# A change to a kernel

A Trainium2 kernel in raw Bass. Each change is traced through the code before it is run; then its result is given, and at the end why.

## The inputs

From the reference program:

~~~python
D_MODEL = 1024
BATCH = 1
SEQ = 256
DEPTH = 2
PL_DIM = 256
N_EVEN = (DEPTH + 1) // 2
N_ODD = DEPTH // 2
CONV_A_WIDTH = D_MODEL
CONV_A_KERNEL = 3
GDN_HEADS = 8
GDN_HEAD_DIM = 128
GDN_WIDTH = GDN_HEADS * GDN_HEAD_DIM
GDN_CONV_KERNEL = 4
GDN_CHUNK = 64
HGRN_HEAD_DIM = 128
HGRN_WIDTH = 2 * D_MODEL
HGRN_HEADS = HGRN_WIDTH // HGRN_HEAD_DIM
HGRN_CHUNK = 32
EVEN_IN = 4 * CONV_A_WIDTH + 4 * GDN_WIDTH + 2 * GDN_HEADS
EVEN_MIX = CONV_A_WIDTH + GDN_WIDTH
ODD_IN = 4 * HGRN_WIDTH
ODD_MIX = HGRN_WIDTH
DEEPNORM_ALPHA = (2.0 * DEPTH) ** 0.25
DEEPNORM_BETA = (8.0 * DEPTH) ** -0.25
NORM_EPS = 1e-5
DEPTH_2 = 1
N_MIXERS = 3
RMS_EPS = 1e-6
BLOCK = 128
NEG = -1e30
SWA_HEAD_DIM = 64
SWA_HEADS = D_MODEL // SWA_HEAD_DIM
SWA_KV_HEADS = SWA_HEADS // 8
SWA_GROUP = SWA_HEADS // SWA_KV_HEADS
WINDOW = 128
SB_HEAD_DIM = 64
SB_HEADS = D_MODEL // SB_HEAD_DIM
RET_QK_DIM = 256
RET_HEADS = D_MODEL // RET_QK_DIM
RET_V_DIM = 2 * RET_QK_DIM
D_FF = 4 * D_MODEL
def setup_inputs(seed=0):
    out = dict(first_inputs(seed))
    for name, value in second_inputs(seed + 1).items():
        if name != "x":
            out[name + "_2"] = value
    return out
def setup_inputs(seed=0):
    import zlib
    import numpy as np
    out = dict(_drawn_inputs(seed))
    spreads = {}
    factors = {'gdn_norm_g': 8.0,
     'lower_bounds': 8.0,
     'hgrn_norm_g': 8.0,
     'attn_norm_2': 6.432,
     'mlp_norm_2': 9.416,
     'final_norm_2': 8.113,
     'swa_sinks_2': 8.0}
    for name, (base, spread) in spreads.items():
        noise = np.random.default_rng([zlib.crc32(name.encode()), seed]).standard_normal(out[name].shape)
        drawn = base * np.exp(spread * noise) if base else spread * noise
        out[name] = __import__('jax').numpy.asarray(drawn.astype(out[name].dtype))
    for name, factor in factors.items():
        out[name] = (out[name] * factor).astype(out[name].dtype)
    return out
~~~

## The kernel

This version passes the check below. Parts that the changes do not touch are left out, as marked.

~~~python
from contextlib import ExitStack
import concourse.bass as bass
from concourse import mybir
F32 = mybir.dt.float32
F32R = mybir.dt.float32r
I32 = mybir.dt.int32
ALU = mybir.AluOpType
ACT = mybir.ActivationFunctionType
AX_X = mybir.AxisListType.X
P = 128
T = 256
NT = T // P
D = 1024
KT = D // P
COLS = 512
RAWK = 4
SPLK = 2
NRAW = 6
# ... lines 19 to 23 left out
AD = 64
# ... lines 25 to 30 left out
C_ID, C_UPTO, C_AFTER, C_ONES = 0, P, 2 * P, 3 * P
# ... lines 32 to 39 left out
GD_PARTS = ("gd_k", "gd_q", "gd_v", "gd_z")
GD_COLUMNS = {"gd_q": 0, "gd_k": 1, "gd_v": 2, "gd_z": 3}
HG_PARTS = ("hg_f", "hg_q", "hg_v", "hg_z")
HG_COLUMNS = {"hg_q": 0, "hg_f": 1, "hg_v": 2, "hg_z": 3}
SKEW = 10
# ... lines 45 to 47 left out
FIRST_OUT = FIRST_YA + 4 * KT
GD_STEPS = FIRST_OUT + SKEW
def load_list():
    def chunks(name, first, n):
        return [(name, first + i, 0, half) for i in range(n) for half in range(2)]
    def out_projection(name):
        first = [(name, c, 0, half) for c in range(2) for half in range(2)]
        return first + [(name, c, 1, half) for half in range(2) for c in range(2)]
    out = [(name, pair, 0, 0) for pair in range(GH // 2) for name in GD_PARTS]
    out += chunks("hcbz", 0, KT) + out_projection("out_even")
# ... lines 58 to 64 left out
LOADS = load_list()
SPLITS = 2 * len(LOADS)
FIRST_SPLIT = {}
# ... lines 68 to 78 left out
GROUPS = [("x_t", 0), ("x_t", 1)] + [(name, p) for p in range(GH // 2) for name in ("gd_kq", "gd_vz")] + [("hcbz", j) for j in range(KT)]
# ... lines 80 to 103 left out
LG = 3 * P + 2
OUT = ("out_even", "out_odd")
def part_count(layer, first, second):
    return 4 * layer + 2 * first + second + 1
def build(nc, a, consts, out):
    with ExitStack() as ctx:
        def sem(name):
            return ctx.enter_context(nc.semaphore(name))
        def sb(name, shape, dt=F32, stack=ctx):
            return stack.enter_context(nc.sbuf_tensor(name, shape, dt))
        raw = sb("raw", [P, NRAW, SPLK * COLS])
        whi = sb("whi", [P, NSPL, SPLK * COLS], F32R)
        wlo = sb("wlo", [P, NSPL, SPLK * COLS], F32R)
# ... lines 117 to 120 left out
        xtok = sb("xtok", [P, NT, D])
        x_hi = sb("x_hi", [P, KT, T], F32R)
        x_lo = sb("x_lo", [P, KT, T], F32R)
        ya_hi = sb("ya_hi", [P, KT, T], F32R)
        ya_lo = sb("ya_lo", [P, KT, T], F32R)
# ... lines 126 to 133 left out
        ident = con[:, C_ID:C_ID + P]
        upto = con[:, C_UPTO:C_UPTO + P]
        after = con[:, C_AFTER:C_AFTER + P]
# ... lines 137 to 142 left out
        with ExitStack() as ph:
# ... lines 144 to 148 left out
            tail_w = sb("tail_w", [P, KT, 16], stack=ph)
            tail_hi = sb("tail_hi", [P, KT, 16], F32R, stack=ph)
            tail_lo = sb("tail_lo", [P, KT, 16], F32R, stack=ph)
# ... lines 152 to 178 left out
        zt = sb("zt", [P, NT, D])
        gb = sb("gb", [P, 2, D])
        eg = sb("eg", [P, 2, COLS])
# ... lines 182 to 188 left out
        with ExitStack() as ph:
            qa = sb("qa", [P, KT, T], stack=ph)
# ... lines 191 to 211 left out
        x_loaded = [sem("x_loaded0"), sem("x_loaded1")]
        consts_loaded = sem("consts_loaded")
        stacks_loaded = sem("stacks_loaded")
        tail_loaded = sem("tail_loaded")
# ... lines 216 to 254 left out
        ya_hi_done = sem("ya_hi_done")
        ya_ready = sem("ya_ready")
        gdn_gates = sem("gdn_gates")
        gdn_products = sem("gdn_products")
        gdn_vector = sem("gdn_vector")
        gdn_exp = sem("gdn_exp")
        gdn_squares = sem("gdn_squares")
        gdn_level = sem("gdn_level")
        gdn_both = sem("gdn_both")
        gdn_rstd = sem("gdn_rstd")
        gdn_hi = sem("gdn_hi")
        gdn_ready = sem("gdn_ready")
        r_done = sem("r_done")
        mean_done = sem("mean_done")
        rstd_done = sem("rstd_done")
        row_spread = sem("row_spread")
        out_half = sem("out_half")
        ln_mean = sem("ln_mean")
        ln_rstd = sem("ln_rstd")
        ln_done = sem("ln_done")
        ln_turned = sem("ln_turned")
        ln_hi = sem("ln_hi")
        ln_ready = sem("ln_ready")
        gate_half = sem("gate_half")
        x2_turned = sem("x2_turned")
        x2_gained = sem("x2_gained")
        x2_hi = sem("x2_hi")
        x2_ready = sem("x2_ready")
        gate_tanh = sem("gate_tanh")
        x2_done = sem("x2_done")
        lb_diff = sem("lb_diff")
        lb_exp = sem("lb_exp")
        lb_done = sem("lb_done")
        hg_act = sem("hg_act")
        hg_decay = sem("hg_decay")
        hg_q = sem("hg_q")
        hg_v = sem("hg_v")
        hg_z = sem("hg_z")
        hg_ranked = sem("hg_ranked")
        hg_moved = sem("hg_moved")
        hg_level_mm = sem("hg_level_mm")
        hg_picked = sem("hg_picked")
        hg_cross_mm = sem("hg_cross_mm")
        hg_cross = sem("hg_cross")
        hg_o = sem("hg_o")
        hg_sq = sem("hg_sq")
        hg_sum = sem("hg_sum")
        hg_rs = sem("hg_rs")
        hg_yg = sem("hg_yg")
        hg_y = sem("hg_y")
        hg_hi = sem("hg_hi")
        hg_ready = sem("hg_ready")
        att_in = sem("att_in")
        att_neg = sem("att_neg")
        att_exp = sem("att_exp")
        att_t = sem("att_t")
        att_pt = sem("att_pt")
        att_sink = sem("att_sink")
        o_half = sem("o_half")
        mlp_turned = sem("mlp_turned")
        mlp_gained = sem("mlp_gained")
        mlp_hi = sem("mlp_hi")
        mlp_ready = sem("mlp_ready")
        att_scale = sem("att_scale")
        att_root = sem("att_root")
        att_o = sem("att_o")
        att_hi = sem("att_hi")
        att_ready = sem("att_ready")
        relu_done = sem("relu_done")
        a_hi_done = sem("a_hi_done")
        a_ready = sem("a_ready")
        final_done = sem("final_done")
        vec_chain, act_chain = sem("vec_chain"), sem("act_chain")
        def pair_of(name, i):
            return DB[PAIR[(name, i)]]
        def unit_slot(u):
            return raw[:, u % NRAW, :]
        def weights(c, part):
            name, i, g, half = c
            k0 = (g * KT + half * RAWK + part * SPLK) * P
            def rows(w, n=SPLK):
                return w[k0:k0 + n * P, :].rearrange("(k p) c -> p k c", p=P)
            def wide(w):
# ... lines 338 to 346 stand in the diff
            if name == "pl":
                return a["w_pl"][i][part * P:(part + 1) * P, :].rearrange("(k p) c -> p k c", p=P)
            tensor, layer, col = {"out_even": ("w_out_even", 0, i), "out_odd": ("w_out_odd", 0, i), "gate": ("w_pl_gate", i // 2, i % 2),
                                  "q_att": ("swa_w_qkv_2", 0, i), "o_att": ("swa_w_o_2", 0, i),
                                  "up": ("mlp_w_up_2", 0, i), "down": ("mlp_w_down_2", 0, i)}[name]
            w = a[tensor][layer]
            return rows(w[:, col * COLS:(col + 1) * COLS])
        ready_at = []
        total = [0] * NRAW
        for u in range(SPLITS):
            total[u % NRAW] += 16 * {"kv_att": 6, "hcbz": 2}.get(LOADS[u // 2][0], 1)
            ready_at.append(total[u % NRAW])
        def score_block(t, head, b):
            return lg[:, t % 3, LG * head + (P + 1) * b:LG * head + (P + 1) * b + P]
        def ranked(p, n):
            if n == 3:
                return q0[:, p % 2, :].rearrange("p (m b c) -> p m b c", b=2, c=64)
            return hw[:, n % 2, :].rearrange("p (m c r) -> p m c r", c=4, r=4 ** n)[:, :, 0:2, :]
        block = ctx.enter_context(nc.Block())
        @block.sync
        def _(sp):
            def load_x(c):
                cols = slice(c * COLS, (c + 1) * COLS)
                for i in range(NT):
                    sp.dma_start(xtok[:, i, cols], a["x"][0, i * P:(i + 1) * P, cols]).then_inc(x_loaded[c], 16)
            load_x(0)
            for u in range(SPLITS):
                c, part, slot = LOADS[u // 2], u % 2, u % NRAW
                if u == 1:
                    load_x(1)
                if u == NRAW:
                    for row, name in ((CONV_A, "conv_a_w"), (LB, "lower_bounds"), (LNG, "ln_g"), (LNB, "ln_b"), (ATTN, "attn_norm_2"),
                                      (MLPN, "mlp_norm_2"), (GDNG, "gdn_norm_g"), (HGRNG, "hgrn_norm_g")):
                        src = a[name][0] if name == "conv_a_w" else a[name]
                        src = src.rearrange("k (t p) -> (k t) p", p=P)
                        sp.dma_start(GAF[row:row + src.shape[0], 1, 0:P], src).then_inc(stacks_loaded, 16)
                if u >= NRAW:
                    sp.wait_ge(lo_done, u - NRAW + 1)
                dst = raw[:, slot, :]
                if c[0] == "kv_att":
                    k0 = (c[3] * RAWK + part * SPLK) * P
                    w = a["swa_w_qkv_2"][0][k0:k0 + SPLK * P, AH * AD:AH * AD + 2 * P]
                    w = w.rearrange("(k p) c -> p k c", p=P)
                    d = dst.rearrange("p (k c) -> p k c", k=SPLK)
                    for j in range(4):
                        sp.dma_start(d[:, :, j * AD:(j + 1) * AD], w[:, :, (j // 2) * AD:(j // 2 + 1) * AD]).then_inc(raw_ready[slot], 16)
                    for r in range(2):
                        sp.dma_start(d[:, :, (2 + r) * P:(3 + r) * P], w[:, :, P:2 * P]).then_inc(raw_ready[slot], 16)
                elif c[0] == "hcbz":
                    d, w = dst.rearrange("p (k s c) -> p k s c", k=SPLK, s=4), weights(c, part)
                    for k in range(SPLK):
                        sp.dma_start(d[:, k], w[:, k]).then_inc(raw_ready[slot], 16)
                else:
                    w = weights(c, part)
                    sp.dma_start(dst.rearrange("p (k c) -> p k c", k=w.shape[1]), w).then_inc(raw_ready[slot], 16)
            for i in range(NT):
                sp.wait_ge(final_done, 2 * i + 1)
                sp.dma_start(out[0, i * P:(i + 1) * P, 0:COLS], zt[:, i, 0:COLS]).then_inc(stored, 16)
        @block.gpsimd
        def _(pool):
            def scales(t):
                pool.wait_ge(att_root, t + 1)
                for first, n in ((0, 2), (2, 1)):
                    o = bass.AP(lg, (t % 3) * 2 * LG + first * (P + 1), [[3 * 2 * LG, P], [LG, 2], [P + 1, n], [1, P]])
                    scale = rsum[:, t % 2, first:first + 2].unsqueeze(2).unsqueeze(3).broadcast_to([P, 2, n, P])
                    ins = pool.tensor_tensor(o, o, scale, ALU.mult)
                ins.then_inc(att_scale, 1)
            for u in range(SPLITS):
                pool.wait_ge(hi_done, u + 1)
                if u >= NSPL:
                    pool.wait_ge(split_used, u - NSPL + 1)
                slot, half = u % NSPL, SPLK * COLS // 2
                first = half if u < FIRST_SPLIT[("up", 0, 0)] else 0
                if first:
                    pool.tensor_tensor(wlo[:, slot, 0:half], unit_slot(u)[:, 0:half], whi[:, slot, 0:half].bitcast(F32), ALU.subtract)
                pool.tensor_tensor(wlo[:, slot, first:2 * half], unit_slot(u)[:, first:2 * half], whi[:, slot, first:2 * half].bitcast(F32),
                                   ALU.subtract).then_inc(lo_done, 1)
                beside = u - FIRST_SPLIT[("q_att", 1, 0)] - AHEAD
                for t in {1: (0,), 2: (1,), 3: (2, 3, 4), 4: (5, 6), 5: (7,)}.get(beside, ()):
                    scales(t)
        @block.tensor
        def _(pe):
            at = {"unit": 0}
            def group_start(name, i):
                if BEFORE[(name, i)] > 0:
                    pe.wait_ge(pair_free[PAIR[(name, i)]], BEFORE[(name, i)])
            def three(out_, lw, rw, start, stop, l_cols=None):
                (lh, ll), (rh, rl_) = lw, rw
                pe.matmul(out_, lh, rh, start=start, stop=False, skip_group_check=True)
                pe.matmul(out_, lh, rl_, start=False, stop=False, skip_group_check=True)
                return pe.matmul(out_, ll, rh, start=False, stop=stop, skip_group_check=True)
            def unit_ready(u=None):
                if u is None:
                    u = at["unit"]
                    at["unit"] += 1
                pe.wait_ge(lo_done, u + 1)
                slot = u % NSPL
                return (whi[:, slot, :].rearrange("p (k c) -> p k c", k=SPLK), wlo[:, slot, :].rearrange("p (k c) -> p k c", k=SPLK))
            def feature_unit(name, i, q, xh, xl, tiles=4):
                if q == 0:
                    group_start(name, i)
                wh, wl = unit_ready()
                bank = pair_of(name, i)
                for kk in range(SPLK):
                    k = q * SPLK + kk
                    for t in range(tiles):
                        cols = slice(t * P, (t + 1) * P)
                        last = three(bank[t // 2][:, (t % 2) * T:(t % 2 + 1) * T], (wh[:, kk, cols], wl[:, kk, cols]),
                                     (xh[:, k, :], xl[:, k, :]), start=(k == 0 and t % 2 == 0), stop=(k == KT - 1))
                return last
            def token_unit(name, i, q, xh, xl, start, stop):
                wh, wl = unit_ready()
                bank = pair_of(name, i)
                for kk in range(SPLK):
                    k = q * SPLK + kk
                    for t in range(NT):
                        tok = slice(t * P, (t + 1) * P)
                        last = three(bank[t][:, :], (xh[:, k, tok], xl[:, k, tok]), (wh[:, kk, :], wl[:, kk, :]),
                                     start=start and kk == 0, stop=stop and kk == SPLK - 1)
                return last
            def dense_feature(name, i, q, xh, xl):
                feature_unit(name, i, q, xh, xl).then_inc(split_used, 1)
            def transposes(name, first, src, source_ready, counts, halves=range(2)):
                for c in halves:
                    pe.wait_ge(source_ready, counts[c])
                    group_start(name, first + c)
                    bank = pair_of(name, first + c)
                    for b in range(2):
# ... lines 475 to 481 stand in the diff
                tok = slice(t * P, (t + 1) * P)
                for kk in range(SPLK):
                    k = q * SPLK + kk
                    last = three(bank[:, :], (xh[:, k, tok], xl[:, k, tok]), (wh[:, kk, :], wl[:, kk, :]),
                                 start=start and kk == 0, stop=stop and kk == SPLK - 1)
                return last
            def part_transposes(layer, c, t, signal):
                bank = pair_of(OUT[layer], c)[t]
                for j in range(4):
                    k = 4 * c + j
                    last = pe.transpose(bank[:, j * P:(j + 1) * P], xtok[:, t, k * P:(k + 1) * P], ident)
                last.then_inc(signal, 1)
            def ln_transposes(layer, t):
                for c in range(2):
                    pe.wait_ge(ln_done, part_count(layer, t, c))
                    part_transposes(layer, c, t, ln_turned)
            def x2_transposes(layer, c, t):
                pe.wait_ge(x2_done, part_count(layer, c, t))
                part_transposes(layer, c, t, x2_turned)
            def layer_tail(layer):
                first = at["unit"] - SKEW
                at["unit"] = FIRST_SPLIT[("gate", 2 * layer, 0)] + 8
                for t in range(NT):
                    for n in range(SKEW, 16):
                        c, q = n // 2 % 2, n % 2 + 2 * (n // 4 % 2)
                        if t == 0:
                            pe.wait_ge((gdn_ready, hg_ready)[layer], (0, 4)[layer] + q + 1)
                        last = token_half(first + n, pair_of(OUT[layer], c)[t], t, q, yb_hi, yb_lo, False, q == 3)
                        if t == 1:
                            last.then_inc(split_used, 1)
                        elif q == 3:
                            last.then_inc(out_half, 1)
                        if t == 1 and n == 14:
                            ln_transposes(layer, 0)
                    if t == 0:
                        p_transposes(layer)
                pe.wait_ge(p_ready, layer + 1)
                for k in range(2):
                    wh, wl = unit_ready(first + 16 + k)
                    for t in range(NT):
                        tok = slice(t * P, (t + 1) * P)
                        for c in range(2):
                            cols = slice(c * COLS, (c + 1) * COLS)
                            w = [x[:, :, :].rearrange("p k c -> p (k c)")[:, cols] for x in (wh, wl)]
                            last = three(SB[2 * t + c][:, :], (p_hi[:, k, tok], p_lo[:, k, tok]), w, start=(k == 0), stop=(k == 1))
                    last.then_inc(split_used, 1)
                for c in range(2):
                    for t in range(NT):
                        for q in range(4):
                            pe.wait_ge(ln_ready, part_count(layer, t, q // 2))
                            last = token_half(first + 18 + 4 * c + q, pair_of(OUT[layer], c)[t], t, q, ya_hi, ya_lo, q == 0, q == 3)
                            if t == 1:
                                last.then_inc(split_used, 1)
                            elif q == 3:
                                last.then_inc(gate_half, 1)
                            if (c, t, q) == (0, 0, 1):
                                ln_transposes(layer, 1)
                            if (c, t, q) == (1, 0, 0):
                                x2_transposes(layer, 0, 0)
                            if (c, t, q) == (1, 0, 3):
                                x2_transposes(layer, 0, 1)
                            if (c, t, q) == (1, 1, 2):
                                x2_transposes(layer, 1, 0)
            def p_transposes(layer):
                pe.wait_ge(p_loaded, 16 * (layer + 1))
                for k in range(2):
                    for t in range(NT):
                        last = pe.transpose(SB[0][:, k * T + t * P:k * T + (t + 1) * P], ptk[:, t, k * P:(k + 1) * P], ident)
                last.then_inc(p_t, 1)
            pe.wait_ge(consts_loaded, 16)
            transposes("x_t", 0, xtok, x_loaded[0], [32, 32], range(1))
            transposes("x_t", 0, xtok, x_loaded[1], [32, 32], range(1, 2))
            def tail():
                pe.wait_ge(tail_low, 1)
                for k in range(KT):
                    last = three(SB[1][0:16, 0:T], (tail_hi[:, k, :], tail_lo[:, k, :]), (x_hi[:, k, :], x_lo[:, k, :]),
                                 start=(k == 0), stop=(k == KT - 1))
                last.then_inc(tail_out, 1)
            def tail_turn():
                pe.wait_ge(tail_rows, 1)
                for t in range(NT):
                    last = pe.transpose(SB[1][:, T + 16 * t:T + 16 * t + 16], hs[0:16, t * P:(t + 1) * P], ident[0:16, 0:16])
                last.then_inc(tail_turned, 1)
            def wide_unit(half, bank, xh, xl, tokens_out=False, u=None):
# ... lines 566 to 570 left out
                for kk in range(4):
                    k = 4 * half + kk
                    for j in range(2):
# ... lines 574 to 578 left out
                        last = three(bank[:, j * T:(j + 1) * T], *ops, start=(k == 0 and j == 0), stop=(k == KT - 1))
                return last
            def gd_dense(n):
                p, part, half = n // 8, GD_PARTS[n // 2 % 4], n % 2
                group = "gd_kq" if part in ("gd_k", "gd_q") else "gd_vz"
# ... lines 584 to 587 left out
                wide_unit(half, pair_of(group, p)[1 if part in ("gd_q", "gd_z") else 0], x_hi, x_lo).then_inc(split_used, 1)
# ... lines 589 to 604 left out
            def gdn(half, s):
                for g in range(2):
# ... lines 607 to 634 left out
                    for u, h in enumerate(heads):
# ... lines 636 to 642 left out
                        elif s == 2:
                            last = pe.transpose(A[:, o], unit(EL[:, g, :], u), ident)
                            if g == 1:
                                last = pe.matmul(B[:, o], gt[:, 5, 1, h:h + 1].broadcast_to([P, P]), upto, start=True, stop=True)
                        elif s == 3:
                            pe.transpose(A[:, o], kT[:, h, tok], ident)
                            last = pe.transpose(B[:, o], vT[:, h, tok], ident)
# ... lines 650 to 665 left out
                    if 6 <= s < 16 and s % 2 == 0:
                        last.then_inc(gdn_level, 1)
                        for u in range(4):
                            last = pe.transpose(B[:, u * P:(u + 1) * P], unit(XN[:, g, :], u), ident)
# ... lines 670 to 689 left out
            for n in range(GD_STEPS):
# ... lines 691 to 696 left out
                if n == 1:
                    pe.wait_ge(taps_loaded, 16)
                    pe.transpose(SB[0][:, 0:STACK_A], stA, ident[0:STACK_A, 0:STACK_A]).then_inc(stack_t, 1)
# ... lines 700 to 703 left out
                if n == 11:
                    pe.wait_ge(stacks_loaded, 128)
                    pe.transpose(SB[2][:, 0:STACK_B], stB, ident[0:STACK_B, 0:STACK_B]).then_inc(stack_t, 1)
# ... lines 707 to 714 left out
            def hg_dense(g):
                p, part, half = g // 8, HG_PARTS[g // 2 % 4], g % 2
                group = "qf" if part in ("hg_f", "hg_q") else "vz"
# ... lines 718 to 722 left out
                last = wide_unit(half, pair_of(group, p)[1 if part in ("hg_f", "hg_z") else 0], x_hi, x_lo, part == "hg_v",
# ... lines 724 to 794 left out
            def root_row():
                for i in range(NT):
                    last = pe.matmul(SB[0][:, i * P:(i + 1) * P], mv[:, i, 2:3].broadcast_to([P, P]), ident, start=True, stop=True)
# ... lines 798 to 807 left out
            for q in range(4):
                wh, wl = unit_ready()
                for kk in range(SPLK):
                    k = q * SPLK + kk
                    for t in range(2):
                        cols = slice(t * P, (t + 1) * P)
                        three(bank[0][:, t * T:(t + 1) * T], (wh[:, kk, cols], wl[:, kk, cols]), (x_hi[:, k, :], x_lo[:, k, :]),
                              start=(k == 0 and t == 0), stop=(k == KT - 1))
                        last = three(bank[1][:, t * P:(t + 1) * P], (x_hi[:, k, cols], x_lo[:, k, cols]),
                                     (wh[:, kk, 2 * P:3 * P], wl[:, kk, 2 * P:3 * P]), start=(k == 0 and t == 0), stop=(k == KT - 1))
# ... lines 818 to 823 left out
            def mlp_transposes(c, t):
                pe.wait_ge(r_done, 2 * t + c + 1)
                bank = pair_of("o_att", c)[t]
                for j in range(4):
                    k = 4 * c + j
                    last = pe.transpose(bank[:, j * P:(j + 1) * P], xtok[:, t, k * P:(k + 1) * P], ident)
                last.then_inc(mlp_turned, 1)
            dense_feature("q_att", 1, 0, x_hi, x_lo)
            for t in range(11):
                if t < 8:
# ... lines 834 to 839 left out
                    for j in range(2):
                        part = slice(j * AD, (j + 1) * AD)
                        pe.matmul(bank[j][:, 0:T], qa[part, t, P:T], ka[part, t // 4, :], start=True, stop=True)
                        last = pe.matmul(bank[j][:, T:T + P], qa[part, t, 0:P], ka[part, t // 4, 0:P], start=True, stop=True)
# ... lines 844 to 848 left out
                if 2 <= t < 10:
# ... lines 850 to 853 left out
                    for j in range(6):
                        b = high_banks[:, j * P:(j + 1) * P]
                        head, block_ = (j // 2, j % 2) if j < 4 else (j - 4, 2)
                        last = pe.transpose(b, score_block(r, head, block_), ident)
                    last.then_inc(att_t, 1)
                if t >= 3:
# ... lines 860 to 864 left out
                    for j in range(2):
                        part = slice(j * AD, (j + 1) * AD)
                        probs = pt[:, r % 2, :]
                        pe.matmul(SB[r % 2][part, 0:P], va[:, 0, v], probs[:, (4 + j) * P:(5 + j) * P], start=True, stop=True)
                        pe.matmul(SB[r % 2][part, P:T], va[:, 0, v], probs[:, 2 * j * P:(2 * j + 1) * P], start=True, stop=False)
                        last = pe.matmul(SB[r % 2][part, P:T], va[:, 1, v], probs[:, (2 * j + 1) * P:(2 * j + 2) * P], start=False, stop=True)
                    last.then_inc(att_o, 1)
            first = at["unit"]
            at["unit"] += 4
            for t, c, q in ((0, 0, 2), (0, 1, 2), (0, 0, 3), (0, 1, 3), (1, 0, 2), (1, 0, 3), (1, 1, 2), (1, 1, 3)):
                pe.wait_ge(att_ready, 2 * q + 2)
                last = token_half(first + 2 * c + q - 2, pair_of("o_att", c)[t], t, q, ya_hi, ya_lo, False, q == 3)
# ... lines 877 to 883 left out
                    mlp_transposes(1, 0)
                if (t, c, q) == (1, 1, 2):
                    mlp_transposes(0, 1)
            for c in range(8):
                for q in range(4):
                    if c == 0:
                        pe.wait_ge(mlp_ready, 3 + q // 2)
                    dense_feature("up", c, q, x_hi, x_lo)
                    if c == 0 and q == 0:
                        mlp_transposes(1, 1)
                if c == 0:
                    pe.wait_ge(rstd_done, 2)
                    root_row()
            for g in range(4):
                for c in range(2):
                    if g == 0:
                        group_start("down", c)
                    for q in range(4):
                        ch = (8 * g + 2 * q) // 4
                        pe.wait_ge(a_ready, 2 * ch + q % 2 + 1)
                        ah, al = act_tiles(ch)
                        wh, wl = unit_ready()
                        bank = pair_of("down", c)
                        for kk in range(SPLK):
                            for t in range(NT):
                                tok = slice(t * P, (t + 1) * P)
                                k = 2 * (q % 2) + kk
                                last = three(bank[t][:, :], (ah[:, k, tok], al[:, k, tok]), (wh[:, kk, :], wl[:, kk, :]),
                                             start=(g == 0 and q == 0 and kk == 0), stop=(g == 3 and q == 3 and kk == 1))
                        last.then_inc(split_used, 1)
        @block.scalar
        def _(act):
            raised = {}
            at = {"unit": 0}
            def link(ins, sem_=act_chain):
                ins.then_inc(sem_, 1)
                settle(sem_)
            def settle(sem_):
                raised[id(sem_)] = raised.get(id(sem_), 0) + 1
                act.wait_ge(sem_, raised[id(sem_)])
            def tables(name):
                if at.get("tables") != name:
                    at["tables"] = name
                    act.preload_act_table_set(name)
            def split_until(end):
                while at["unit"] < min(end, SPLITS):
                    u = at["unit"]
                    act.wait_ge(raw_ready[u % NRAW], ready_at[u])
                    if u >= NSPL:
                        act.wait_ge(split_used, u - NSPL + 1)
                        act.wait_ge(lo_done, u - NSPL + 1)
                    act.activation(whi[:, u % NSPL, :], unit_slot(u), ACT.Copy).then_inc(hi_done, 1)
                    at["unit"] += 1
            def group_ready(name, i):
                if (name, i) in UNITS_DONE:
                    act.wait_ge(split_used, UNITS_DONE[(name, i)])
                else:
                    act.wait_ge(turned, TURNED[(name, i)])
            def take_hi(src, hi, base, parts=range(4)):
                for b in parts:
                    act.wait_ge(xf_done, base + b + 1)
                    act.activation(hi[:, 2 * b:2 * b + 2, :], src[:, b % 2, :].rearrange("p (k t) -> p k t", k=2), ACT.Copy).then_inc(xhi_done, 1)
                    settle(xhi_done)
            def take_p(layer):
                act.wait_ge(p_t, layer + 1)
                act.activation(p_hi[:, :, :], SB[0][:, :].rearrange("p (k t) -> p k t", k=2), ACT.Copy).then_inc(p_hi_done, 1)
                settle(p_hi_done)
            def load_rows(layer):
                act.dma_start(ptk[:, :, :], a["p"][layer, 0].rearrange("(t p) c -> p t c", p=P)).then_inc(p_loaded, 16)
                act.dma_start(gb[:, 0, :], a["ln_g"][layer:layer + 1, :].broadcast_to([P, D])).then_inc(norm_rows, 16)
                act.dma_start(gb[:, 1, :], a["ln_b"][layer:layer + 1, :].broadcast_to([P, D])).then_inc(norm_rows, 16)
            def rstd(n, eps):
                tables(LOG_TABLES)
                act.wait_ge(mean_done, n + 1)
                link(act.activation(mv[:, :, 2:3], mv[:, :, 1:2], ACT.Ln, bias=eps))
# ... lines 959 to 965 stand in the diff
            tables(SILU_TABLES)
            take_hi(xf0, x_hi, 0, range(2))
            split_until(1)
            take_hi(xf0, x_hi, 0, range(2, 4))
            split_until(AHEAD)
            act.wait_ge(tail_loaded, 16)
            act.activation(tail_hi[:, :, :], tail_w[:, :, :], ACT.Copy).then_inc(tail_split, 1)
            settle(tail_split)
            def gates():
                act.wait_ge(tail_turned, 1)
                act.activation(gt[:, 0:2, :, :].rearrange("p s t h -> p t s h"),
                    SB[1][:, T:T + 32].rearrange("p (t s h) -> p t s h", t=2, s=2), ACT.Copy).then_inc(tail_copied, 1)
                settle(tail_copied)
                link(act.activation(gt[:, 2, :, :], gt[:, 0, :, :], ACT.Tanh, scale=0.5))
                tables(LOG_TABLES)
                act.wait_ge(rows_loaded, 32)
                act.activation(gate_rows[:, 0, :], gate_rows[:, 0, :], ACT.Exp).then_inc(gates_tanh, 1)
                settle(gates_tanh)
                act.wait_ge(gates_abs, 1)
                link(act.activation(gt[:, 4, :, :], gt[:, 4, :, :], ACT.Exp))
                act.activation(gt[:, 4, :, :], gt[:, 4, :, :], ACT.Ln, bias=1.0).then_inc(gates_log, 1)
                settle(gates_log)
                tables(SILU_TABLES)
            PART = {"k": (0, GH, 0), "q": (1, 0, 1), "v": (2, 2 * GH, 0)}
            def conv_taps(p, part):
                si, col, b = PART[part]
                group_ready("gd_" + part, p)
                bank = pair_of("gd_vz" if part == "v" else "gd_kq", p)[b]
                if p == 0 and part == "k":
                    act.wait_ge(cols_taken, 1)
                if p > 0 and part == "k":
                    act.wait_ge(k_sums, p)
                for i in range(2):
                    w = 3 * 24 + GD_COLUMNS["gd_" + part] * GH + 2 * p + i
                    cols = slice(i * T, (i + 1) * T)
                    act.activation(cv[:, si, cols], bank[:, cols], ACT.Identity, scale=colA[:, w:w + 1]).then_inc(conv_tap, 1)
                    settle(conv_tap)
            def conv_gate(p, part):
                si = PART[part][0]
                act.wait_ge(conv_done, 2 * (3 * p + si) + 2)
                dst = {"k": kT, "q": qT, "v": vT}[part][:, 2 * p:2 * p + 2, :]
                act.activation(dst, cv[:, si, :].rearrange("p (h t) -> p h t", h=2), ACT.Silu).then_inc(conv_silu, 1)
                settle(conv_silu)
                if part == "k":
                    act.activation(cv[:, 0, :].rearrange("p (h t) -> p h t", h=2), dst, ACT.Square).then_inc(k_squares, 1)
                    settle(k_squares)
            def gain(p):
                group_ready("gd_z", p)
                act.activation(szb[:, 2 * p:2 * p + 2, :], pair_of("gd_vz", p)[1][:, :].rearrange("p (h t) -> p h t", h=2), ACT.Silu).then_inc(z_gain, 1)
                settle(z_gain)
                act.sem_inc(pair_free[PAIR[("gd_vz", p)]], 1)
            def key_norms(half):
                hh = slice(4 * half, 4 * half + 4)
                act.wait_ge(k_taken, 2 * half + 2)
                link(act.activation(kn[:, 1, :, hh], kn[:, 0, :, hh], ACT.Ln, bias=1e-6))
                link(act.activation(kn[:, 2, :, hh], kn[:, 1, :, hh], ACT.Exp, scale=-0.5))
                act.activation(kn[:, 3, :, hh], kn[:, 1, :, hh], ACT.Exp, scale=-1.0).then_inc(k_norms, 1)
                settle(k_norms)
            def gdn(half, s):
                for g in range(2):
                    A, B = SB[2 * g], SB[2 * g + 1]
                    if s == 0:
                        act.wait_ge(gdn_products, pe_step(half, 0, g))
                        link(act.activation(A[:, :], A[:, :], ACT.Exp))
                        act.activation(B[:, :], B[:, :], ACT.Exp).then_inc(gdn_exp, 1)
                        settle(gdn_exp)
                    if s == 2 and g == 1:
                        act.wait_ge(gdn_products, pe_step(half, 2, 1))
                        act.activation(B[:, :], B[:, :], ACT.Exp).then_inc(gdn_exp, 1)
                        settle(gdn_exp)
                    if s == 18:
                        act.wait_ge(gdn_vector, dve_step(half, 17, 0))
                        hh = 4 * half + 2 * g
                        link(act.activation(B[:, :].rearrange("p (h t) -> p h t", h=2), qT[:, hh:hh + 2, :], ACT.Square,
                                            scale=(EPS * P * Q_SPREAD) ** 0.5))
                    if s == 19:
                        act.wait_ge(gdn_products, pe_step(half, 19, g))
                        act.activation(EL[:, g, :], A[:, :], ACT.Square).then_inc(gdn_squares, 1)
                        settle(gdn_squares)
                    if s == 20:
                        act.wait_ge(gdn_products, pe_step(half, 20, g))
                        link(act.activation(B[:, :], B[:, :], ACT.Ln, scale=1.0 / P, bias=EPS * Q_SPREAD * 1e-6))
                        act.activation(B[:, :], B[:, :], ACT.Exp, scale=-0.5).then_inc(gdn_rstd, 1)
                        settle(gdn_rstd)
# ... lines 1050 to 1075 left out
            for n in range(GD_STEPS):
# ... lines 1077 to 1100 left out
                for j in range(KT):
# ... lines 1102 to 1158 left out
            def layer_end(layer):
                first = FIRST_SPLIT[(OUT[layer], 0, 0)]
                split_until(first + 16)
                tables(LOG_TABLES)
                take_p(layer)
                split_until(first + 17)
                tile_rstd(layer, 0)
                split_until(first + 21)
                ln_high(layer, 0)
                split_until(first + 22)
                tile_rstd(layer, 1)
                split_until(first + 24)
# ... lines 1171 to 1173 left out
                split_until(first + 27)
                gate_at(layer, 0, 1)
                split_until(first + 28)
# ... lines 1177 to 1179 left out
                split_until(first + 30)
# ... lines 1181 to 1272 left out
            act.dma_start(gb[:, 0, :], a["final_norm_2"].rearrange("(o n) -> o n", o=1).broadcast_to([P, D])).then_inc(norm_rows, 16)
            split_until(FIRST_SPLIT[("q_att", 1, 0)] + AHEAD)
            def sinks(t):
                rows = lg[:, t % 3, :].rearrange("p (h c) -> p h c", h=2)[:, :, P:2 * P + 2:P + 1]
                act.activation(rows, sink_row[:, 2 * t:2 * t + 2].unsqueeze(2).broadcast_to([P, 2, 2]), ACT.Copy, scale=-1.0).then_inc(att_sink, 1)
# ... lines 1278 to 1281 left out
            for t in range(11):
                if t < 4:
                    split_until(FIRST_SPLIT[("q_att", 1, 0)] + t + 1 + AHEAD)
                if t < 8:
                    act.wait_ge(att_neg, t + 1)
                    for r in range(4):
                        head, tile = r % 2, r // 2
                        part = lg[:, t % 3, LG * head:LG * head + 2 * P + 1] if tile == 0 else lg[:, t % 3, LG * head + 2 * P + 1:LG * (head + 1)]
                        act.activation(part, part, ACT.Exp, bias=st_att[:, t % 2, 0, r:r + 1], scale=-1.0,
# ... lines 1291 to 1329 left out
            act.dma_start(out[0, 0:P, COLS:D], zt[:, 0, COLS:D]).then_inc(stored, 16)
            act.wait_ge(final_done, 4)
            act.dma_start(out[0, P:T, COLS:D], zt[:, 1, COLS:D]).then_inc(stored, 16)
            act.wait_ge(stored, 64)
        @block.vector
        def _(vec):
# ... lines 1336 to 1349 left out
            def take(name, first, src, hi, lo, base, gain=None, offset=None, parts=range(4)):
                def low(b):
                    vec.wait_ge(xhi_done, base + b + 1)
                    vec.tensor_tensor(lo[:, 2 * b:2 * b + 2, :], src[:, b % 2, :].rearrange("p (k t) -> p k t", k=2),
                        hi[:, 2 * b:2 * b + 2, :].bitcast(F32), ALU.subtract).then_inc(x_ready, 1)
                    settle(x_ready)
                for b in parts:
                    c, half = b // 2, b % 2
                    if half == 0:
                        group_ready(name, first + c)
                    bank = pair_of(name, first + c)[half]
                    if gain is None:
                        vec.tensor_copy(src[:, b % 2, :], bank[:, :]).then_inc(xf_done, 1)
                        settle(xf_done)
                    else:
                        for j in range(2):
                            k = 2 * b + j
                            o, i_ = src[:, b % 2, j * T:(j + 1) * T], bank[:, j * T:(j + 1) * T]
# ... lines 1368 to 1373 left out
                    if half == 1:
                        free(name, first + c)
# ... lines 1376 to 1381 left out
            vec.tensor_tensor(tail_lo[:, :, :], tail_w[:, :, :], tail_hi[:, :, :].bitcast(F32), ALU.subtract).then_inc(tail_low, 1)
# ... lines 1383 to 1424 left out
            def conv(p, part, i):
                si, b = {"k": (0, 0), "q": (1, 1), "v": (2, 0)}[part]
                n = 2 * (3 * p + si) + i
                vec.wait_ge(conv_tap, 2 * (3 * p + si) + 2)
                bank = pair_of("gd_vz" if part == "v" else "gd_kq", p)[b]
                for back in range(1, 4):
                    w = (3 - back) * 24 + GD_COLUMNS["gd_" + part] * GH + 2 * p + i
# ... lines 1432 to 1447 left out
            def gdn(half, s):
                for g in range(2):
# ... lines 1450 to 1465 left out
                    elif s == 2:
# ... lines 1467 to 1473 left out
                        link(vec.tensor_tensor(four(XN[:, g, :]), four(XN[:, g, :]), all4(ident), ALU.add))
                        link(vec.tensor_tensor(four(XT[:, g, :]), four(XT[:, g, :]), all4(ident), ALU.add))
# ... lines 1476 to 1545 left out
            for n in range(GD_STEPS):
# ... lines 1547 to 1567 left out
                for j in range(KT):
# ... lines 1569 to 1586 left out
            def part_stats(c, i):
                link(vec.bn_stats(stats[:, i, c, :], xtok[:, i, c * COLS:(c + 1) * COLS]))
# ... lines 1589 to 1595 left out
            def out_residual(layer, t):
                for c in range(2):
# ... lines 1598 to 1601 left out
                    bank, cols = pair_of(OUT[layer], c)[t], slice(c * COLS, (c + 1) * COLS)
# ... lines 1603 to 1605 left out
            def ln_gain(layer, t):
                vec.wait_ge(norm_rows, 32 * (layer + 1))
                for c in range(2):
                    bank, cols = pair_of(OUT[layer], c)[t], slice(c * COLS, (c + 1) * COLS)
                    link(vec.scalar_tensor_tensor(bank[:, :], bank[:, :], mv[:, t, 0:1], gb[:, 0, cols], ALU.subtract, ALU.mult))
            def ln_offset(layer, t):
                vec.wait_ge(ln_rstd, 2 * layer + t + 1)
                for c in range(2):
                    bank, cols = pair_of(OUT[layer], c)[t], slice(c * COLS, (c + 1) * COLS)
# ... lines 1615 to 1622 left out
            def gated(layer, c, t):
# ... lines 1624 to 1626 left out
                bank, o = SB[2 * t + c], xtok[:, t, c * COLS:(c + 1) * COLS]
# ... lines 1628 to 1694 left out
            def hg_diagonal(p):
# ... lines 1696 to 1698 left out
                vec.copy_predicated(four(AA[:, p % 2, :]), all4(ident).bitcast(I32), four(SB[0])).then_inc(hg_picked, 1)
# ... lines 1700 to 1808 left out
            def scores(t):
# ... lines 1810 to 1814 left out
                rows = lg[:, t % 3, :].rearrange("p (h c) -> p h c", h=2)
# ... lines 1816 to 1823 left out
                link(vec.tensor_reduce(st_att[:, par, 0, 0:2], rows[:, :, 0:2 * P + 1], AX_X, ALU.min))
                vec.tensor_reduce(st_att[:, par, 0, 2:4], rows[:, :, 2 * P + 1:LG], AX_X, ALU.min).then_inc(att_neg, 1)
# ... lines 1826 to 1849 left out
            def o_residual(c, t):
# ... lines 1851 to 1854 left out
                o = xtok[:, t, c * COLS:(c + 1) * COLS]
# ... lines 1856 to 1902 left out
            for c in range(2):
                group_ready("down", c)
                for i in range(NT):
                    o = xtok[:, i, c * COLS:(c + 1) * COLS]
# ... lines 1907 to 1913 left out
            for i in range(NT):
                vec.wait_ge(rstd_done, 3 + i)
                for c in range(2):
                    cols = slice(c * COLS, (c + 1) * COLS)
                    vec.scalar_tensor_tensor(zt[:, i, cols], xtok[:, i, cols], mv[:, i, 2:3], gb[:, 0, cols], ALU.mult, ALU.mult).then_inc(final_done, 1)
                    settle(final_done)
def shape_constants():
# ... lines 1921 to 1932 left out
    for n, s in enumerate((1, 4, 16)):
        same = np.arange(P)[:, None] // (4 * s) == np.arange(P // (4 * s))[None, :]
        block = np.arange(P) // s % 4
        rows = np.stack([block == b for b in (0, 0, 0, 1, 2, 1)], 1)
        mask = (same[:, :, None] & rows[:, None, :])[:, :, :, None].repeat(s, 3)
# ... lines 1938 to 1944 left out
_INS = ["x", "p", "w_in_even", "conv_a_w", "conv_b_w", "a_log", "dt_bias", "gdn_norm_g", "w_out_even", "w_in_odd",
        "lower_bounds", "hgrn_norm_g", "w_out_odd", "ln_g", "ln_b", "w_pl", "w_pl_gate", "attn_norm_2", "mlp_norm_2",
        "final_norm_2", "swa_w_qkv_2", "swa_sinks_2", "swa_w_o_2", "mlp_w_up_2", "mlp_w_down_2"]
def kernel(**inputs):
# ... lines 1949 to 1961 left out
    out = nc.dram_tensor("out_0_dram", (1, T, D), F32, kind="ExternalOutput").ap()
# ... lines 1963 to 1965 left out
~~~

## The check

Each version is built for the chip and then run in the instruction-level simulator with its race detector on. The run must end, and the outputs must be finite and agree with the reference within bounds. A version can fail by a data race, a semaphore race, a deadlock, NaN or inf, wrong values, a read of memory that it has not written, or a refusal by the build. The simulator fills memory that was never written with NaN and refuses most reads of bytes that still belong to an earlier tile.

## Change 1, to the kernel above

~~~diff
--- before.py
+++ after.py
@@ -338,9 +338,11 @@
                 return w[part * RAWK * P:(part + 1) * RAWK * P, :].rearrange("(k p) c -> p k c", p=P)
             if name in GD_COLUMNS:
                 first = (4 + GD_COLUMNS[name]) * D + i * 2 * P
-                return wide(a["w_in_even"][0][:, first:first + 2 * P])
+                return a["w_in_even"][0][:, first:first + 2 * P].rearrange("(p k) c -> p k c", k=KT)[:, part * RAWK:(part + 1) * RAWK, :]
             if name == "hcbz":
-                return rows(a["w_in_even"][0][:, 0:4 * D]).rearrange("p k (s c) -> p k s c", s=4)[:, :, :, i * P:(i + 1) * P]
+                k = half * RAWK + part * SPLK
+                w = a["w_in_even"][0][:, 0:4 * D].rearrange("(p k) (s c) -> p k s c", k=KT, s=4)
+                return w[:, k:k + SPLK, :, i * P:(i + 1) * P]
             if name in HG_COLUMNS:
                 first = HG_COLUMNS[name] * 2 * D + i * 2 * P
                 return wide(a["w_in_odd"][0][:, first:first + 2 * P])
@@ -475,7 +477,8 @@
                         for j in range(2):
                             for t in range(NT):
                                 k = 4 * c + 2 * b + j
-                                last = pe.transpose(bank[b][:, j * T + t * P:j * T + (t + 1) * P], src[:, t, k * P:(k + 1) * P], ident)
+                                last = pe.transpose(bank[b][:, j * T + t * P:j * T + (t + 1) * P],
+                                                    src[:, t, :].rearrange("p (c k) -> p k c", k=KT)[:, k, :], ident)
                     last.then_inc(turned, 1)
             def token_half(u, bank, t, q, xh, xl, start, stop):
                 wh, wl = unit_ready(u)
@@ -959,7 +962,7 @@
                 act.activation(mv[:, :, 2:3], mv[:, :, 2:3], ACT.Exp, scale=-0.5).then_inc(rstd_done, 1)
                 settle(rstd_done)
             act.dma_start(con[:, 0:C_NEG], consts[:, 0:C_NEG]).then_inc(consts_loaded, 16)
-            act.dma_start(tail_w[:, :, :], a["w_in_even"][0][:, 8 * D:8 * D + 16].rearrange("(k p) c -> p k c", p=P)).then_inc(tail_loaded, 16)
+            act.dma_start(tail_w[:, :, :], a["w_in_even"][0][:, 8 * D:8 * D + 16].rearrange("(p k) c -> p k c", k=KT)).then_inc(tail_loaded, 16)
             act.dma_start(stA, a["conv_b_w"][0].rearrange("k (t p) -> (k t) p", p=P)).then_inc(taps_loaded, 16)
             act.dma_start(gate_rows[:, 0, :], a["a_log"][0:1, :].broadcast_to([P, GH])).then_inc(rows_loaded, 16)
             act.dma_start(gate_rows[:, 1, :], a["dt_bias"][0:1, :].broadcast_to([P, GH])).then_inc(rows_loaded, 16)
~~~

### Trace

1. The hunks, in order.
   - `weights`, `GD_COLUMNS` branch: the DRAM rows of `w_in_even` are regrouped from `(k p)` to `(p k)`. The `raw` slots receive them, counted by `raw_ready`.
   - `weights`, `hcbz` branch: the same regrouping, with a slice of `SPLK` values of k.
   - `transposes` on PE: the source columns change from a block of 128 to a stride of 8, read from `xtok` into the `x_t` PSUM pair.
   - The `tail_w` DMA on the scalar queue: `(p k)` rows, counted by `tail_loaded`.

2. GD weights. The old `wide` slice took rows `part*RAWK*P` to `(part+1)*RAWK*P`, so k is 0..3 for part 0 and 4..7 for part 1. The new view is [128, 8, 256], sliced `part * RAWK:(part + 1) * RAWK`, giving [128, 4, 256]. The SP line `dst.rearrange("p (k c) -> p k c", k=w.shape[1])` splits 1024 elements into 4 x 256. The shapes match, and partition p of chunk k holds row 8p+k. Runs of 256 fp32 stay contiguous.

3. `hcbz` weights. `k = half * RAWK + part * SPLK` gives 0, 2, 4, 6 over (half, part). The old k0 was the same number times 128, since `chunks` sets g = 0. The result is [128, 2, 4, 128]. SP sends `w[:, k]` as [128, 4, 128] to `d[:, k]`, twice, and `ready_at` still counts 2 x 16. This closes with rows 8p+k in chunk k.

4. Tail. `(p k) c -> p k c` on [1024, 16] gives [128, 8, 16], the shape of `tail_w`. One DMA still adds 16. `tail()` pairs `tail_hi[:, k, :]` with `x_hi[:, k, :]`, so it needs x in the same order.

5. Does x get the same order? `src[:, t, :].rearrange("p (c k) -> p k c", k=KT)[:, k, :]` picks columns 8c+k for c = 0..127. The transpose puts column 8p+k on partition p. With k = 4c+2b+j, as before, chunk k of `x_hi` holds features 8p+k, matching the weights. A contraction over all k and p is independent of this order. The printed odd-layer and later weights keep `(k p)`, and they read activations from `part_transposes` and `mlp_transposes`, which keep 128-column blocks. The two printed calls of `transposes` are both for `x_t`. Arithmetic on fully loaded data is consistent.

6. Legality of the strided operand. It is an SBUF read of [128, 128] fp32 with partitions in dim 0 and an element step of 8 inside the row. The last column is 127*8+7 = 1023, inside D = 1024. The PSUM output slice is unchanged, `j * T + t * P`, within 512 columns. Nothing here goes out of bounds.

7. When is `xtok` written? `load_x(c)` writes `cols = slice(c * COLS, (c + 1) * COLS)` for i = 0, 1, each DMA incrementing `x_loaded[c]` by 16. So `x_loaded[0] >= 32` means columns 0..511 of both token tiles. Columns 512..1023 are written by `load_x(1)`, issued at `u == 1`, after the first weight DMA, and they raise only `x_loaded[1]`.

8. What does PE wait for? The first call is `transposes("x_t", 0, xtok, x_loaded[0], [32, 32], range(1))`. It does `pe.wait_ge(source_ready, counts[c])` with c = 0, that is `x_loaded[0] >= 32`, and before it `consts_loaded >= 16`.
   - First trip, b=0, j=0, t=0, k=0: columns 0, 8, ..., 504, then 512, ..., 1016. Half of the 128 columns lie in the second half.
   - Middle trip, k=2: columns up to 1018.
   - Last trip, b=1, j=1, t=1, k=3: columns 3, ..., 1019.
   Before the change, k = 0..3 read columns 0..511 only, so the wait covered the read.

9. Does anything else order `load_x(1)` before these reads? `consts_loaded` is raised by a DMA on the scalar queue for `con`. `x_loaded[0]` comes from earlier DMAs on SP. The wait on `x_loaded[1]` belongs to the second call, after these transposes in PE order. By the Trainium skill's DMA page, only the full semaphore count shows that data landed, and here the completion of the `con` DMA or of the earlier `load_x(0)` DMAs says nothing about `load_x(1)`. So PE reads columns 512..1019 while a DMA may be writing them, or before it has started.

10. The second call, c = 1, k = 4..7, follows both waits in PE order, so its reads of all 1024 columns are covered.

11. Weighing. Rows, chunks and counts agree, but the c = 0 transposes and the `load_x(1)` writes touch the same `xtok` bytes with no wait between them on any schedule. Depending on timing, the read could also meet unwritten NaN bytes, but the missing order is certain regardless. The forecast is a data race on `xtok[:, :, 512:1024]`.

Verdict before the run: it fails with a data race (chance of passing: 3 in 100).

### Result

The version failed with a data race.

~~~text
RaceCondition: Single-core race (core 0)
READ(xtok) without proper synchronization with prior op WRITE(xtok) that updates x_loaded1 to 16, but this READ only waited on x_loaded1 >= 0. The prior op is SDMA packets on HWDGE queue of SP (qSPDynamicHW) engines 0,1,2,3,4,5,6,7,8,9,10,11,12,13,14,15 (#3 on engine 0).
Prior Instruction I-55 :  SP DMACopy out=[dt.float32@xtok_set+512:[[2048, 128], [1, 512]]] in=[dt.float32@in_x_dram_set+512:[[1024, 128], [1, 512]]] queue=qSPDynamicHW mode=Copy oob_is_err=True cce_op=AluOpType.bypass single_packet=False ant_dge_precooked=True  update:S[x_loaded1]+=16
Current Instruction I-1658 :  PE Matmult wait:S[x_loaded0]>=32 out=[dt.float32@dense00_set:[[512, 128], [1, 128]]] in=[dt.float32@con_set:[[2560, 128], [1, 128]], dt.float32@xtok_set:[[2048, 128], [8, 128]]] start_tensor_calc=True stop_tensor_calc=True is_transpose=True tile_size=(128, 128) tile_position=(0, 0) 
~~~

## Trying a fix

Step 8 found it: the message's PE Matmult reads `xtok` at step 8 after only `x_loaded0>=32`, while I-55 writes columns from 512 and raises `x_loaded1`. PE needs `x_loaded[1] >= 32`, both token tiles, before the first `transposes` call.

~~~diff
--- before.py
+++ after.py
@@ -553,4 +553,5 @@
                 last.then_inc(p_t, 1)
             pe.wait_ge(consts_loaded, 16)
+            pe.wait_ge(x_loaded[1], 32)
             transposes("x_t", 0, xtok, x_loaded[0], [32, 32], range(1))
             transposes("x_t", 0, xtok, x_loaded[1], [32, 32], range(1, 2))
~~~

The two DMAs of `load_x(1)` raise `x_loaded[1]` to 32, so both column halves have landed before any transpose. SP issues them at `u == 1`, before its first `lo_done` wait at `u == NRAW`, so no cycle forms. Rows and columns share the order 8p+k, so the products agree apart from rounding. The remaining risk is a left-out line that calls `transposes` or relies on the old feature order. Chance of passing: 92 in 100.

The patched version passed the check.

The pass confirms that the added wait orders the c = 0 transposes after the second-half load, and that the reordered rows and columns agree within the bounds. The patch cures the fault and keeps all of change 1. Under change 1 every c = 0 transpose reads both column halves, so none of them can rightly run before the second-half load has landed. The added wait makes the second call's own wait on `x_loaded[1]` redundant. No hunk was tested alone, and the patched version was not run on a chip.

## Why change 1 failed

The rule is on the Trainium skill's DMA page: a DMA's data is known to have landed once its full semaphore count arrives. The completion of the first-half loads, issued earlier, or of the `con` load on the other queue, does not show that the second half has landed. Before the change, block reads kept the c = 0 transposes inside the columns that their own semaphore covered. A chip could therefore read stale columns (not run).

The trace in hindsight. Steps 7 to 9 decided it, and they hold. One clause of step 5 is too broad: not all the later weights read activations from `part_transposes` and `mlp_transposes`, since `out_odd` reads `yb_hi`, `o_att` reads `ya_hi` after `att_ready`, and `down` reads `act_tiles(ch)`. The forecast did not rest on it. Step 5 found the arithmetic consistent, which the failing run could not test, as the race came first. The patched version leaves that arithmetic alone and passed, which bears it out. The failing run bears out step 9, that nothing else ordered the second-half load before the read: the READ "only waited on x_loaded1 >= 0". Step 11's unwritten bytes remain a possibility that no run shows.

To carry over. When a permutation turns a block read into a strided one, recount the elements that each instruction touches, from the lowest to the highest. When the buffer is loaded in pieces, check that the waits before the instruction cover every piece in which those elements lie.
